# A change to a kernel

A Trainium2 kernel in Tile. Each change is traced through the code before it is run; then its result is given, and at the end why.

## The inputs

From the reference program:

~~~python
D_MODEL = 1024
BATCH = 1
SEQ = 256
DEPTH = 2
N_A = DEPTH // 2
N_B = DEPTH - N_A
HEAD_DIM = 64
MEM_LEN = 256
N_MEM_HEADS = 4
MEM_WIDTH = N_MEM_HEADS * HEAD_DIM
MIX_WIDTH = D_MODEL - MEM_WIDTH
CONV_CH = MIX_WIDTH
CONV_WIDTH = 31
N_FOX_HEADS = MIX_WIDTH // HEAD_DIM
D_FF = 2816
FFN_CONV_WIDTH = 3
BLOCK_Q = 128
RMS_EPS = 1e-6
LN_EPS = 1e-5
N_A_2 = DEPTH // 2
N_B_2 = DEPTH - N_A_2
PLE_DIM = 256
EPS = 1e-6
NEG = -1e30
BIG = 1e30
RET_HEADS = D_MODEL // 256
RET_QK_DIM = D_MODEL // RET_HEADS
RET_V_DIM = 2 * RET_QK_DIM
RET_QK_W = RET_HEADS * RET_QK_DIM
RET_V_W = RET_HEADS * RET_V_DIM
RET_CHUNK = 128
ROPE_BASE = 10000.0
NSA_DK = 128
NSA_DV = 128
NSA_W = 2 * D_MODEL
NSA_HEADS = NSA_W // NSA_DV
NSA_GROUPS = 4
NSA_HPG = NSA_HEADS // NSA_GROUPS
NSA_KV_W = NSA_GROUPS * NSA_DK
CMP_LEN = 32
CMP_STRIDE = 16
CMP_HIDDEN = 256
SEL_BLOCK = 64
N_SEL = 16
WIN = 512
Q_BLOCK = 128
_drawn_inputs = setup_inputs
def setup_inputs(seed=0):
    out = dict(first_inputs(seed))
    for name, value in second_inputs(seed + 1).items():
        if name != "x":
            out[name + "_2"] = value
    return out
def setup_inputs(seed=0):
    import zlib
    import numpy as np
    out = dict(_drawn_inputs(seed))
    spreads = {}
    factors = {'b_glu': 3.452,
     'ln_b': 3.761,
     'g_mem': 8.0,
     'ret_norm_2': 3.12,
     'ret_gn_2': 6.287,
     'kv_norm_2': 8.0,
     'cmp_pe_k_2': 8.0,
     'cmp_pe_v_2': 60.202,
     'nsa_norm_2': 8.0,
     'ple_norm_2': 42.734,
     'final_norm_2': 7.985}
    for name, (base, spread) in spreads.items():
        noise = np.random.default_rng([zlib.crc32(name.encode()), seed]).standard_normal(out[name].shape)
        drawn = base * np.exp(spread * noise) if base else spread * noise
        out[name] = __import__('jax').numpy.asarray(drawn.astype(out[name].dtype))
    for name, factor in factors.items():
        out[name] = (out[name] * factor).astype(out[name].dtype)
    return out
~~~

## The kernel

This version passes the check below. Parts that the changes do not touch are left out, as marked.

~~~python
from contextlib import ExitStack
import numpy as np
import concourse.bass as bass
import concourse.tile as tile
from concourse import mybir
from concourse._compat import with_exitstack
F32 = mybir.dt.float32
F32R = mybir.dt.float32r
AF = mybir.ActivationFunctionType
OP = mybir.AluOpType
AX = mybir.AxisListType
P = 128
T = 256
D = 1024
KD = D // P
NFF = 2816 // P
UNIT = 1024
NEG = -1e30
WBUFS = 6
LOOK = 4 * UNIT + 768
NSLOTS = 45
LATE = 7
NDEF = 5
ORDER = ["g0", "g1", "c0", "q", "g2", "c1", "M", "k0", "g3", "c2", "a", "g4", "c3", "g5", "c4", "c5", "e0", "k1", "L"]
NATIVE = ("a", "ag", "qm0_", "dg", "mk", "mv", "em0_")
GROUP = 4
GAPS = {"pg1_0": 512, "qm1_0": 512, "rg0_0": 512, "dn1_0": 512, "wo1_0": 512, "up1_0": 512}
XNORM = 2
LNACT = ((0, 1),)
YB = 4
ONEMEAN = ("ffn0", "ffn1")
RTB = 2
CMP = ["kc", "ks", "kw", "w1k", "vc", "vs", "w1v", "vw"]
EMB = 1
FEED1 = 1
TOKPOS = 2
NSCALE = 0
LOS = [("wo0_g", 1, 0), ("up0_0", 0, 0), ("up0_4", 4, 0), ("dn0_0", 5, 2), ("qm1_0", 5, 1),
       ("vb0", 4, 0), ("kb0", 3, 2), ("wo1_0", 2, 0), ("up1_0", 3, 1), ("dn1_0", 7, 5),
       ("rq0_0", 7, 1), ("ro0", 8, 4), ("pg0_0", 6, 2), ("kc0", 3, 0), ("w1k", 0, 0),
       ("vc0", 4, 2), ("ng0", 2, 1), ("pg1_0", 5, 2), ("em1_0", 5, 1)]
NLOAD = 1
XDVE = (1, 3, 5, 7)
PART = {"wo1_": (6, 7), "ro": (6, 12), "no": (2, 12)}
NPE = (5, 5, 5, 5, 5, 5)
NACT = (8, 9, 9, 9, 9, 8)
def _fm(w, order=None):
    k, n = w.shape
    a = w.reshape(k // P, P, n // P, P)
    if order is not None:
        a = a[order]
    return [a[:, :, c, :].transpose(1, 0, 2).reshape(P, k) for c in range(n // P)]
def _tm(w):
    k, n = w.shape
    return w.reshape(k // P, P, n).transpose(1, 0, 2).reshape(P, -1)
class Layout:
    def __init__(self):
        self.off, self.width = {}, {}
        self.gap, self.native = {}, set()
        self.n = 0
        self.parts = []
    def add(self, name, width, arr=None):
        self.off[name], self.width[name] = self.n, width
        self.n += width
        if arr is not None:
            assert arr.shape == (P, width), (name, arr.shape, width)
            self.parts.append(arr)
def weight_stream(I):
    L = Layout()
    def add(name, arr):
        gap = -L.n % UNIT if name == "wo0_g" else GAPS.get(name, 0)
        if gap:
            L.add(f"gap {name}", gap, np.zeros((P, gap), np.float32))
        L.gap[name] = gap
        if name.rstrip("0123456789") in NATIVE or name[:2] in ("mk", "mv"):
            L.native.update(range(L.n // UNIT, (L.n + arr.shape[1] - 1) // UNIT + 1))
        L.add(name, arr.shape[1], arr)
    wa = _fm(I["w_in_a"][0])
    kv = []
    for l in range(2):
        wm = I["w_mem_kv"][l]
        kv.append(_fm(wm[:, :256]) + [_tm(wm[:, 256:])])
    def glu(c):
        add(f"a{c}", wa[c])
        add(f"ag{c}", wa[6 + c])
    def conv(c):
        w = I["w_dw_a"][0]
        d = np.zeros((P, NPE[c], P), np.float32)
        if not NPE[c]:
            return
        for j in range(NPE[c]):
            d[np.arange(P), j, np.arange(P)] = w[j, P * c:P * c + P]
        add(f"dg{c}", d.reshape(P, -1))
    def mem_kv(l):
        for nm, a in zip((f"mk{l}_0", f"mk{l}_1", f"mv{l}"), kv[l]):
            add(nm, a)
    for op in ORDER:
        if op[0] == "e":
            for c, a in enumerate(_fm(I["ple_w_emb_2"][int(op[1])])):
                add(f"em{op[1]}_{c}", a)
        elif op[0] == "g":
            glu(int(op[1]))
        elif op[0] == "c":
            conv(int(op[1]))
        elif op[0] == "k":
            mem_kv(int(op[1]))
        elif op == "q":
            add("qm0_0", wa[12])
            add("qm0_1", wa[13])
    mem_first = [6, 7, 0, 1, 2, 3, 4, 5]
    def out(nm, w, order=None):
        n, kp = PART[nm]
        ch = _fm(w, order)
        for c in range(n):
            add(f"{nm}{c}", ch[c][:, :P * kp])
        for c in range(n):
            add(f"{nm}{c}b", ch[c][:, P * kp:])
        for c in range(n, KD):
            add(f"{nm}{c}", ch[c])
    ch = _fm(I["w_out"][0], mem_first)
    g = np.stack([c.reshape(P, KD, P) for c in ch[:GROUP]], axis=2)
    add("wo0_g", g.reshape(P, -1))
    for c in range(GROUP, KD):
        add(f"wo0_{c}", ch[c])
    ffn_stream(add, I, 0)
    wk = I["w_kvf"]
    wb = _fm(I["w_in_b"][0])
    for c in range(2):
        add(f"qm1_{c}", wb[6 + c])
    add("vb0", _tm(np.ascontiguousarray(wk[:, 768:1280])))
    add("vb1", _tm(np.ascontiguousarray(wk[:, 1280:1536])))
    kk = _fm(np.ascontiguousarray(wk[:, :768]))
    for c in range(6):
        add(f"kb{c}", kk[c])
# ... lines 135 to 137 left out
    r = I["ret_w_in_2"][0]
    rq, rk, rv, rg = _fm(r[:, :1024]), _fm(r[:, 1024:2048]), r[:, 2048:4096], _fm(r[:, 4096:])
    for h in range(4):
        for c in range(2):
# ... lines 142 to 151 left out
    for nm in CMP:
        if nm in ("kc", "ks", "kw", "vc"):
            for c, a in enumerate(_fm(six[("kc", "vc", "ks", "", "kw").index(nm)])):
                add(f"{nm}{c}", a)
        elif nm in ("vs", "vw"):
            add(nm, _tm(six[3 if nm == "vs" else 5]))
        else:
            add(nm, _tm(I["cmp_w1_k_2" if nm == "w1k" else "cmp_w1_v_2"]))
    wn = I["nsa_w_in_2"][0]
    nq, ng = _fm(wn[:, :2048]), _fm(wn[:, 2048:4096])
    for h in range(4):
        add(f"nq{h}", nq[h])
    for p in range(8):
        for h in (2 * p, 2 * p + 1):
            add(f"ng{h}", ng[h])
        if p < 6:
            for h in (2 * p + 4, 2 * p + 5):
                add(f"nq{h}", nq[h])
    out("no", I["nsa_w_out_2"][0])
    ple_stream(add, I, 1)
    pad = -L.n % UNIT
    if pad:
        add("pad", np.zeros((P, pad), np.float32))
    return L
def ffn_stream(add, I, l):
    up, dn = _fm(I["w_up"][l]), _fm(I["w_down"][l])
    for c in range(NFF):
        add(f"up{l}_{c}", up[c])
        add(f"uv{l}_{c}", up[NFF + c])
    for c in range(KD):
        add(f"dn{l}_{c}", dn[c])
def ple_stream(add, I, l):
    em, ga = _fm(I["ple_w_emb_2"][l]), _fm(I["ple_w_gate_2"][l])
    for c in range(KD):
        if f"e{l}" not in ORDER:
            add(f"em{l}_{c}", em[c])
        add(f"pg{l}_{c}", ga[c])
def params(I):
    L = Layout()
    def cols(name, v):
        v = np.asarray(v).reshape(-1)
        n = -(-v.size // P)
        a = np.zeros((n * P,), np.float32)
        a[:v.size] = v
        L.add(name, n, a.reshape(n, P).T)
    cols("g_mix0", I["g_mix"][0])
    cols("b_glu", I["b_glu"][0])
    L.add("ident", P, np.eye(P, dtype=np.float32))
    L.add("early", 0)
    cols("g_mem", I["g_mem"])
    cols("b_dw_a", I["b_dw_a"][0])
    w = I["w_dw_a"][0].reshape(31, 6, P)
    L.add("w_dw_a", 186, w.transpose(2, 1, 0).reshape(P, 186))
    L.add("mid", 0)
    cols("g_mix1", I["g_mix"][1])
    for l in range(2):
        cols(f"g_ffn{l}", I["g_ffn"][l])
    for nm in ("g_kv", "g_final", "kv_norm_2", "final_norm_2"):
        cols(nm, I[nm])
    cols("ret_norm", I["ret_norm_2"][0])
    cols("nsa_norm", I["nsa_norm_2"][0])
    for l in range(2):
        cols(f"ple_norm{l}", I["ple_norm_2"][l])
    cols("ln_g", I["ln_g"][0])
    cols("ln_b", I["ln_b"][0])
    for l in range(2):
        w = I["w_dw_f"][l].reshape(3, 2 * NFF, P)
        L.add(f"w_dw_f{l}", 6 * NFF, w.transpose(2, 1, 0).reshape(P, 6 * NFF))
        cols(f"b_dw_f{l}", I["b_dw_f"][l])
    bf = np.zeros(P, np.float32)
    bf[0:6], bf[32:38] = I["b_f"][0::2], I["b_f"][1::2]
    cols("b_f", bf)
    cols("ret_gn", I["ret_gn_2"][0])
    L.add("pe_k", 32, I["cmp_pe_k_2"].T)
    L.add("pe_v", 32, I["cmp_pe_v_2"].T)
    return L
def constants():
    L = Layout()
# ... lines 230 to 250 left out
def rope_decay():
    half = 128
    f32 = np.float32
    inv = np.power(f32(10000.0), -np.arange(half, dtype=f32) / f32(half)).astype(f32)
    ang = (np.arange(T, dtype=f32)[:, None] * inv[None, :]).astype(f32).astype(np.float64)
    cs = np.concatenate([np.cos(ang).T, np.sin(ang).T], axis=1).astype(np.float32)
# ... lines 257 to 259 left out
    for h in range(4):
        d = np.where(n >= m, np.exp(np.maximum(n - m, 0) * lg[h]) / 16.0, 0.0)
        dd.append(d.reshape(2, P, T).transpose(1, 0, 2).reshape(P, 2 * T))
    return cs, np.concatenate(dd, axis=1).astype(np.float32)
def small_weights(I):
    L = Layout()
    wf = np.zeros((D, 38), np.float32)
    wf[:, 0:6], wf[:, 32:38] = I["w_kvf"][:, 1536::2], I["w_kvf"][:, 1537::2]
    L.add("f", 304, _tm(wf))
    L.add("bg", 384, _tm(np.ascontiguousarray(I["nsa_w_in_2"][0][:, 4096:])))
    L.add("w2k", 256, _tm(I["cmp_w2_k_2"]))
    L.add("w2v", 256, _tm(I["cmp_w2_v_2"]))
    return L
def _chunks_t(a):
    t, d = a.shape
    return np.ascontiguousarray(a.T.reshape(d // P, P, t).transpose(1, 0, 2).reshape(P, -1))
class Slots:
    def __init__(self, pool, n):
        self.free, self.n = [], 0
        self.add(pool, n)
        self.low = n
    def add(self, pool, n):
        self.free += [pool.tile([P, 512], F32R, name=f"slot{i}") for i in range(self.n, self.n + n)]
        self.n += n
    def get(self):
        t = self.free.pop(0)
        self.low = min(self.low, len(self.free))
        return t
    def put(self, *ts):
        self.free.extend(ts)
class Split:
    def __init__(self, slot):
        self.slot = slot
        self.hi = slot[:, 0:256]
        self.lo = slot[:, 256:512]
@with_exitstack
def block_kernel(ctx, tc, A, out, WL, PL, CL, SL, stop=None, dbg=None):
    nc = tc.nc
    pe, act, dve, pool = nc.tensor, nc.scalar, nc.vector, nc.gpsimd
    const = ctx.enter_context(tc.tile_pool(name="const", bufs=1))
    wraw = ctx.enter_context(tc.tile_pool(name="wraw", bufs=4))
    wspl = ctx.enter_context(tc.tile_pool(name="wspl", bufs=WBUFS))
    fp = ctx.enter_context(tc.tile_pool(name="fp", bufs=2))
    tiny = ctx.enter_context(tc.tile_pool(name="tiny", bufs=4))
    dram = ctx.enter_context(tc.tile_pool(name="dram", bufs=1, space=bass.MemoryType.DRAM))
    psum = ctx.enter_context(tc.tile_pool(name="psum", bufs=1, space=bass.MemoryType.PSUM))
    slots = Slots(const, NSLOTS - LATE)
    cnt = [0]
    def name(p="t"):
        cnt[0] += 1
        return f"{p}{cnt[0]}"
    NBANK = {"acc": 3, "s": 2, "pt": 2, "o": 1}
    WIDE = ("acc", "acc", "acc", "s", "s", "pt", "pt")
    wide = [True, 0, ("acc", "acc", "pt", "acc", "pt")]
    def bank(tag=None):
        if tag is None:
            tag = "acc"
            if wide[0]:
                tag = wide[2][wide[1] % len(wide[2])]
                wide[1] += 1
        return psum.tile([P, 512], F32, tag=tag, name=name(tag), bufs=NBANK[tag])
    def f1(tag="f", w=256, bufs=8):
        return fp.tile([P, w], F32, tag=tag, name=name(tag), bufs=bufs)
# ... lines 323 to 326 left out
    def phase(nm):
        phases.close()
        if nm == "ffn0":
            slots.add(late.enter_context(tc.tile_pool(name="late", bufs=1)), LATE)
        cur[0] = phases.enter_context(tc.tile_pool(name=nm, bufs=1))
    def g1(tag, w=256, bufs=1):
        return cur[0].tile([P, w], F32, tag=tag, name=name(tag), bufs=bufs)
    def tn(w=2, rows=P):
        return tiny.tile([rows, w], F32, tag=f"tn{w}", name=name("tn"))
    def f32(ap):
        return ap.bitcast(F32)
    one = const.tile([P, 1], F32, name="one")
    pool.memset(one, 1.0)
    act.activation(one, one, AF.Tanh)
    par = const.tile([P, PL.n], F32, name="par")
    early = PL.off["early"]
    nc.sync.dma_start(par[:, 0:early], A["par"][:, 0:early])
    xall = const.tile([P, KD * T], F32, name="xall")
    x = [xall[:, T * k:T * k + T] for k in range(KD)]
    def pcol(nm, c=0):
        o = PL.off[nm] + c
        return par[:, o:o + 1]
    ws = A["ws"]
    NU = ws.shape[0]
    raw, whi, wlo = {}, {}, {}
    state = {"dma": 0, "split": 0, "next": 0}
    lo_from = [(WL.off[nm] // UNIT, n, ph) for nm, n, ph in LOS]
    def lo_on_pool(i):
        u, n, ph = [a for a in lo_from if a[0] <= i][-1]
        return n and (i - u) % n == ph
    def load(n):
        while state["dma"] < min(n, NU):
            i = state["dma"]
            if i in WL.native:
                raw[i] = wspl.tile([P, UNIT], F32, tag=("whi", "wlo")[i % 2], name=f"wf{i}")
            else:
                raw[i] = wraw.tile([P, UNIT], F32, tag="raw", name=f"raw{i}")
            nc.sync.dma_start(raw[i], ws[i])
            state["dma"] += 1
    def advance(off):
        u = off // UNIT
        ahead = (off + LOOK) // UNIT
        load(ahead + 4 if ahead else 1)
        while state["split"] < NU and state["split"] <= ahead:
            i = state["split"]
            if i in WL.native:
                state["split"] += 1
                continue
            whi[i] = wspl.tile([P, UNIT], F32R, tag="whi", name=f"whi{i}")
            wlo[i] = wspl.tile([P, UNIT], F32R, tag="wlo", name=f"wlo{i}")
            act.copy(whi[i], raw[i])
            on_pool = lo_on_pool(i)
            eng = pool if on_pool else dve
            eng.tensor_tensor(wlo[i], raw[i], f32(whi[i]), op=OP.subtract)
            state["split"] += 1
        for d in (raw, whi, wlo):
            for i in [i for i in d if i < u]:
                del d[i]
    def wblk(nm, o, n):
        off = WL.off[nm] + o
        assert off == state["next"] + (WL.gap[nm] if o == 0 else 0), nm
        state["next"] = off + n
        advance(off)
        u, c = divmod(off, UNIT)
        if u in WL.native:
            return raw[u][:, c:c + n], None
        return whi[u][:, c:c + n], wlo[u][:, c:c + n]
    tok = [xall[:, D * tt:D * tt + D] for tt in range(2)]
    for i in range(3):
        if i == TOKPOS:
            load(1)
        if i < 2:
            nc.sync.dma_start(tok[i], A["xtok"][i])
    load(NLOAD)
    mid = PL.off["mid"]
    nc.sync.dma_start(par[:, early:mid], A["par"][:, early:mid])
    advance(-LOOK)
    cst = const.tile([P, CL.n], F32, name="cst")
    def ccol(nm, n):
        o = CL.off[nm]
        return cst[:, o:o + n]
    ident = par[:, PL.off["ident"]:PL.off["ident"] + P]
    ones = const.tile([P, P], F32, name="ones")
    pool.memset(ones, 1.0)
    mhalf = const.tile([P, 2], F32, name="mhalf")
    pool.memset(mhalf, -0.5)
    def mm3(ps, ahi, alo, bhi, blo, start, stop):
        pe.matmul(ps, lhsT=ahi, rhs=bhi, start=start, stop=False)
        pe.matmul(ps, lhsT=ahi, rhs=blo, start=False, stop=False)
        pe.matmul(ps, lhsT=alo, rhs=bhi, start=False, stop=stop)
    def pv(ps, terms, start=True, stop=True):
        n = len(terms)
        for i, (ah, al, bh, bl) in enumerate(terms):
            pe.matmul(ps, lhsT=ah, rhs=bh, start=start and i == 0, stop=False)
            pe.matmul(ps, lhsT=al, rhs=bh, start=False, stop=False)
        for i, (ah, al, bh, bl) in enumerate(terms):
            pe.matmul(ps, lhsT=ah, rhs=bl, start=False, stop=stop and i == n - 1)
    def proj(ps, nm, X, start=True, stop=True):
        for k, s in enumerate(X):
            hi, lo = wblk(nm, P * k, P)
            if lo is None:
                pe.matmul(ps, lhsT=hi, rhs=s, start=start and k == 0, stop=stop and k == len(X) - 1)
                continue
            mm3(ps, hi, lo, s.hi, s.lo, start and k == 0, stop and k == len(X) - 1)
    def proj_tm(pss, nm, X, n):
        for k in range(len(X)):
            hi, lo = wblk(nm, n * k, n)
            for tt in range(2):
                c = slice(P * tt, P * tt + P)
                if lo is None:
                    pe.matmul(pss[tt], lhsT=X[k][:, c], rhs=hi, start=k == 0, stop=k == len(X) - 1)
                    continue
                pe.matmul(pss[tt], lhsT=X[k].hi[:, c], rhs=hi, start=k == 0, stop=False)
                pe.matmul(pss[tt], lhsT=X[k].hi[:, c], rhs=lo, start=False, stop=False)
                pe.matmul(pss[tt], lhsT=X[k].lo[:, c], rhs=hi, start=False, stop=k == len(X) - 1)
    def split(src, hi, lo):
        act.copy(hi, src)
        dve.tensor_tensor(lo, src, f32(hi), op=OP.subtract)
    def new_split(src):
        s = Split(slots.get())
        split(src, s.hi, s.lo)
        return s
    def scaled_split(src, col, eng=act):
        s = Split(slots.get())
        if eng is act:
            act.activation(s.hi, src, AF.Copy, scale=col)
        else:
            eng.tensor_scalar(s.hi, src, col, None, op0=OP.mult)
        dve.scalar_tensor_tensor(s.lo, src, col, f32(s.hi), op0=OP.mult, op1=OP.subtract)
        return s
    def free(*ss):
        for s in ss:
            slots.put(s.slot)
    class Rms:
        def __init__(self, name):
            self.name, self.acc, self.last = name, None, None
        def feed(self, src, col=None):
            if self.last is not None:
                pool.tensor_tensor(self.acc, self.acc, self.last, op=OP.add)
            first = self.acc is None
            q = f1("sqa", bufs=2) if first else f1("sq", bufs=3)
            if col is None:
                act.activation(q, src, AF.Square)
            else:
                act.activation(q, src, AF.Square, scale=col)
            if first:
                self.acc = q
            else:
                self.last = q
        def mean(self):
            if self.name in ONEMEAN and self.last is not None:
                pool.tensor_tensor(self.acc, self.acc, self.last, op=OP.add)
                self.last = None
            ps = bank("o")
            for tt in range(2):
                c = slice(P * tt, P * tt + P)
                one = self.last is None
                pe.matmul(ps[:, tt:tt + 1], lhsT=self.acc[:, c], rhs=ones[:, 0:1], start=True, stop=one)
                if not one:
                    pe.matmul(ps[:, tt:tt + 1], lhsT=self.last[:, c], rhs=ones[:, 0:1], start=False, stop=True)
            return ps[:, 0:2]
        def col(self, eps=1e-6):
            v = tn()
            dve.tensor_scalar(v, self.mean(), 1.0 / D, eps, op0=OP.mult, op1=OP.add)
            return rsqrt(v)
    def rsqrt(v, w=2):
        r = tn(w)
        pool.tensor_tensor(r, v, mhalf[:, 0:w], op=OP.pow)
        return r
    def spread(cols, keep=None, both=False):
        dg = f1("dg", 256, bufs=1)
        for tt in range(2):
            dve.tensor_scalar(dg[:, P * tt:P * tt + P], ident, cols[:, tt:tt + 1], None, op0=OP.mult)
        ps = bank("o")
        pe.matmul(ps[:, 0:256], lhsT=ones, rhs=dg, start=True, stop=True)
        rb = f1("rb", bufs=3) if keep is None else g1(keep)
        act.copy(rb, ps[:, 0:256])
        return (rb, ps[:, 0:256]) if both else rb
    def transpose(o, i):
        pe.transpose(o, i, ident)
    def residual(ps, k):
        dve.tensor_tensor(x[k], ps, x[k], op=OP.add)
    done = []
    def dump(nm, ap):
        if dbg is not None and nm in dbg:
            nc.sync.dma_start(dbg[nm], ap)
    SC64 = 0.125
    phase("conv")
    def token_stats(t, junk, ss, tt):
        c = ss[:, tt:tt + 1]
        act.activation(junk, t, AF.Square, accum_out=c)
        dve.tensor_scalar(c, c, 1.0 / D, 1e-6, op0=OP.mult, op1=OP.add)
        pool.tensor_tensor(c, c, mhalf[:, 0:1], op=OP.pow)
        return c
    r0 = tn()
    junk = wraw.tile([P, UNIT], F32, tag="raw", name="junk")
    for tt in range(2):
        r = token_stats(tok[tt], junk, r0, tt)
        if tt == XNORM:
            act.activation(tok[tt], tok[tt], AF.Copy, scale=r)
        else:
            dve.tensor_scalar(tok[tt], tok[tt], r, None, op0=OP.mult)
    X = []
    for k in range(KD):
        ps = bank()[:, 0:256]
        for tt in range(2):
            transpose(ps[:, P * tt:P * tt + P], tok[tt][:, P * k:P * k + P])
        t = g1("xf", bufs=8)
        if k in XDVE:
            dve.tensor_scalar(t, ps, pcol("g_mix0", k), None, op0=OP.mult)
        else:
            act.activation(t, ps, AF.Copy, scale=pcol("g_mix0", k))
        X.append(t)
    bgh = const.tile([P, 12], F32, name="bgh")
    o = PL.off["b_glu"]
    dve.tensor_scalar(bgh, par[:, o:o + 12], 0.5, None, op0=OP.mult)
    def scaled_chunk(ps, rb):
        t = f1()
        dve.tensor_tensor(t, ps, rb, op=OP.mult)
        return t
    def mem_k(l, c):
        ps = bank()[:, 0:256]
        proj(ps, f"mk{l}_{c}", M)
        k = pad_slots()
        pad_split(scaled_chunk(ps, rbm), k)
        return k
    def mem_v(l):
        V = []
        b2 = [bank()[:, 0:256], bank()[:, 0:256]]
        proj_tm(b2, f"mv{l}", M, 256)
        for tt in range(2):
            v = Split(slots.get())
            act.activation(v.hi, b2[tt], AF.Copy, scale=rmk[:, tt:tt + 1])
            dve.scalar_tensor_tensor(v.lo, b2[tt], rmk[:, tt:tt + 1], f32(v.hi), op0=OP.mult, op1=OP.subtract)
            V.append(v)
        return V
    def pad_slots():
        ss = [Split(slots.get()) for _ in range(2)]
        for e, t in enumerate(ss):
            pool.memset(f32(t.slot[64 - 64 * e:128 - 64 * e, :]), 0.0)
        return ss
    def pad_split(src, ss):
        for e, t in enumerate(ss):
            r = slice(64 * e, 64 * e + 64)
            split(src[r, :], t.hi[r, :], t.lo[r, :])
    def pair_split(ops):
        s = Split(slots.get())
        for e in range(2):
            r = slice(64 * e, 64 * e + 64)
            split(ops[r, 256 * e:256 * e + 256], s.hi[r, :], s.lo[r, :])
        return s
    def mem_attention(l, Q, K, V, tag="s"):
        O = []
        for p in range(2):
            ops = bank("o")
            for s in range(2):
                sb = bank(tag)
                for tt in range(2):
                    c = slice(P * tt, P * tt + P)
                    mm3(sb[:, 256 * tt:256 * tt + 256], Q[p].hi[:, c], Q[p].lo[:, c],
                        K[p][s].hi, K[p][s].lo, True, True)
                mx, sm, nb = tn(), tn(), tn()
                dve.tensor_reduce(mx, sb.rearrange("q (t k) -> q t k", t=2), axis=AX.X, op=OP.max)
                dve.tensor_scalar(nb, mx, -SC64, None, op0=OP.mult)
                pt = f1("p", 512, bufs=2)
                for tt in range(2):
                    act.activation(pt[:, 256 * tt:256 * tt + 256], sb[:, 256 * tt:256 * tt + 256], AF.Exp,
                                   bias=nb[:, tt:tt + 1], scale=SC64, accum_out=sm[:, tt:tt + 1])
                rc = tn()
                dve.reciprocal(rc, sm)
                for tt in range(2):
                    dve.tensor_scalar(pt[:, 256 * tt:256 * tt + 256], pt[:, 256 * tt:256 * tt + 256],
                                      rc[:, tt:tt + 1], None, op0=OP.mult)
                pb = bank("pt")
                for tt in range(2):
                    for kt in range(2):
                        transpose(pb[:, 256 * kt + P * tt:256 * kt + P * tt + P],
                                  pt[:, 256 * tt + P * kt:256 * tt + P * kt + P])
                hi, lo = slots.get(), slots.get()
                split(pb, hi, lo)
                vc = slice(P * p, P * p + P)
# ... lines 608 to 610 left out
                slots.put(hi, lo)
            O.append(pair_split(ops))
        return O
    def mem_q(l, X, rb):
        Q = []
        for c in range(2):
            ps = bank()[:, 0:256]
            proj(ps, f"qm{l}_{c}", X)
            Q.append(new_split(ps if rb is None else scaled_chunk(ps, rb)))
        return Q
    y = []
    def glu(c):
        pa, pg = bank()[:, 0:256], bank()[:, 0:256]
        proj(pa, f"a{c}", X)
        proj(pg, f"ag{c}", X)
        v = g1("vp", 286, bufs=2)
        pool.memset(v[:, 0:30], 0.0)
        tg, ta = f1(), f1()
        act.activation(tg, pg, AF.Tanh, bias=bgh[:, 6 + c:7 + c], scale=0.5)
        act.activation(ta, pa, AF.Identity, bias=bgh[:, c:c + 1], scale=0.5)
        dve.scalar_tensor_tensor(v[:, 30:286], tg, 1.0, ta, op0=OP.add, op1=OP.mult)
        return v
    def conv31(c, v):
        def w(j):
            return pcol("w_dw_a", 31 * c + j)
        ps = bank("s")[:, 0:256]
        for j in range(NPE[c]):
            pe.matmul(ps, lhsT=wblk(f"dg{c}", P * j, P)[0], rhs=v[:, j:j + 256], start=j == 0, stop=j == NPE[c] - 1)
        ja = 31 - NACT[c]
        acc, acc2 = g1("y", bufs=YB), g1("cvc", bufs=2)
        act.activation(acc2, v[:, ja:ja + 256], AF.Identity, scale=w(ja), bias=pcol("b_dw_a", c))
        for j in range(ja + 1, 31):
            t = g1("cvt", bufs=2)
            act.activation(t, v[:, j:j + 256], AF.Copy, scale=w(j))
            pool.tensor_tensor(acc2, acc2, t, op=OP.add)
        for j in range(NPE[c], ja):
            dve.scalar_tensor_tensor(ps, v[:, j:j + 256], w(j), ps, op0=OP.mult, op1=OP.add)
        dve.tensor_tensor(acc, ps, acc2, op=OP.add)
        y.append(acc)
        if c % 2:
            pb = bank()
            for tt in range(2):
# ... lines 653 to 655 left out
                dve.bn_stats(bst[tt][:, c // 2, :], pb[:, 256 * tt:256 * tt + 256])
            yn.append(xall[:, 256 * (c - 1):256 * (c + 1)])
            if c < 5:
                act.copy(yn[-1], pb)
                pb = yn[-1]
            yt.append(pb)
    M, Km = [], []
    rmk = const.tile([P, 2], F32, name="rmk")
    def mem_in():
        nonlocal rbm
        for tt in range(2):
            t = wraw.tile([P, UNIT], F32, tag="raw", name=name("tok"))
            nc.sync.dma_start(t, A["mtok"][tt])
            token_stats(t, t, rmk, tt)
        rbm = spread(rmk, keep="rbm")
        for k in range(KD):
            mk = g1("mem", bufs=8)
            nc.sync.dma_start(mk, A["memt"][:, T * k:T * k + T])
            act.activation(mk, mk, AF.Copy, scale=pcol("g_mem", k))
            M.append(mk)
        nc.sync.dma_start(par[:, mid:PL.n], A["par"][:, mid:PL.n])
        nc.sync.dma_start(cst, A["cst"])
    rbm = None
    bst = [tiny.tile([P, 3, 6], F32, tag="bst", name=name("bst"), bufs=2) for _ in range(2)]
    Y, yt, yn = [], [], []
    def layer_norm():
        mv = tn(4)
        for tt in range(2):
            dve.bn_aggr(mv[:, 2 * tt:2 * tt + 2], bst[tt])
        mvv = mv.rearrange("p (t a) -> p t a", a=2)
        ve, nm = tn(), tn()
        dve.tensor_scalar(ve, mvv[:, :, 1], 1e-5, None, op0=OP.add)
        rl = rsqrt(ve)
        dve.scalar_tensor_tensor(nm, mvv[:, :, 0], -1.0, rl, op0=OP.mult, op1=OP.mult)
        for j in range(3):
            for tt in range(2):
                o, i = (t[:, 256 * tt:256 * tt + 256] for t in (yn[j], yt[j]))
                r, n = rl[:, tt:tt + 1], nm[:, tt:tt + 1]
                if (j, tt) in LNACT:
                    act.activation(o, i, AF.Identity, scale=r, bias=n)
                else:
                    dve.tensor_scalar(o, i, r, n, op0=OP.mult, op1=OP.add)
            for c in (2 * j, 2 * j + 1):
                ps = bank()[:, 0:256]
                for tt in range(2):
                    o = 256 * tt + P * (c % 2)
                    transpose(ps[:, P * tt:P * tt + P], yn[j][:, o:o + P])
                t = f1()
                act.activation(t, ps, AF.Silu, scale=pcol("ln_g", c), bias=pcol("ln_b", c))
                Y.append(new_split(t))
        for k in range(0, KD, 2):
            nc.sync.dma_start(xall[:, T * k:T * k + 2 * T], A["xt"][:, T * k:T * k + 2 * T])
    def load_p(l, native=False):
        E = []
        for c in range(2):
            t = f1()
            nc.sync.dma_start(t, A["pt"][:, 512 * l + 256 * c:512 * l + 256 * c + 256])
            E.append(t if native else new_split(t))
        return E
    def ple_emb(l):
        E = load_p(l, native=True)
        emb[l] = dram.tile([P, KD * T], F32, name=f"emb{l}")
        for o in range(0, KD, 2):
            ps = bank()
            for e in range(2):
                proj(ps[:, T * e:T * e + T], f"em{l}_{o + e}", E)
            t = g1("em", 512, bufs=EMB)
            act.copy(t, ps)
            nc.sync.dma_start(emb[l][:, T * o:T * o + 512], t)
    emb = {}
    vs = {}
    for op in ORDER:
        if op[0] == "e":
            ple_emb(int(op[1]))
        elif op[0] == "g":
            vs[op[1]] = glu(int(op[1]))
        elif op[0] == "c":
            conv31(int(op[1]), vs.pop(op[1]))
        elif op == "M":
            mem_in()
        elif op == "q":
            Qm = mem_q(0, X, None)
        elif op == "L":
            layer_norm()
        elif op[0] == "k":
            l = int(op[1])
            Km, Vm = [mem_k(l, 0), mem_k(l, 1)], mem_v(l)
        elif op == "a":
            Om = mem_attention(0, Qm, Km, Vm, "acc")
            free(*Qm, *Km[0], *Km[1], *Vm)
    wide[2] = WIDE
    def out_part(nm, o, H):
        ps = bank()[:, 0:256]
        proj(ps, f"{nm}{o}", H[:PART[nm][1]], stop=False)
        return ps
    def out_proj(nm, H, gains, stats, held=None):
        G = [[] for _ in gains]
        n, kp = PART.get(nm, (0, 0))
        held = held or []
        for o in range(KD):
            if n == 0 and o < len(held):
                ps = held[o]
            elif o < n:
                if o == 0:
                    for a in range(len(held), n):
                        held.append(out_part(nm, a, H))
                ps = held[o]
                proj(ps, f"{nm}{o}b", H[kp:], start=False)
            else:
                ps = bank()[:, 0:256]
                proj(ps, f"{nm}{o}", H)
            residual(ps, o)
            if not FEED1:
                for i, g in enumerate(gains):
                    G[i].append(scaled_split(x[o], pcol(g, o) if isinstance(g, str) else g[:, o:o + 1]))
            for s, g in stats:
                s.feed(x[o], None if g is None else pcol(g, o))
            if FEED1:
                for i, g in enumerate(gains):
                    G[i].append(scaled_split(x[o], pcol(g, o) if isinstance(g, str) else g[:, o:o + 1]))
        return G
    def ffn(l, X, st, gains, stats):
# ... lines 778 to 780 left out
        w, b = f"w_dw_f{l}", f"b_dw_f{l}"
        def half(nm, c, ch, nrm):
            ps = bank()[:, 0:256]
            proj(ps, f"{nm}{l}_{c}", XN if nrm else X)
            u = ps
            if not nrm:
                u = f1()
                dve.tensor_tensor(u, ps, rb, op=OP.mult)
            a = g1("ca", bufs=4)
            act.activation(a, u, AF.Identity, scale=pcol(w, 3 * ch + 2), bias=pcol(b, ch))
            dve.scalar_tensor_tensor(a[:, 1:256], u[:, 0:255], pcol(w, 3 * ch + 1), a[:, 1:256], op0=OP.mult, op1=OP.add)
            dve.scalar_tensor_tensor(a[:, 2:256], u[:, 0:254], pcol(w, 3 * ch), a[:, 2:256], op0=OP.mult, op1=OP.add)
            return a
        rb = spread(st.col())
        XN = []
        for c in range(NFF):
            nrm = c >= NDEF
            if c and not nrm:
                per = KD // (NDEF - 1)
                for k in range(per * (c - 1), per * c):
                    t = f1()
                    dve.scalar_tensor_tensor(t, x[k], pcol(f"g_ffn{l}", k), rb, op0=OP.mult, op1=OP.mult)
                    XN.append(new_split(t))
            if c == NDEF:
                free(*X)
            g = half("up", c, c, nrm)
            s = g1("cs", bufs=2)
            act.activation(s, g, AF.Silu)
            v = half("uv", c, NFF + c, nrm)
            t = g1("ch", bufs=2)
            dve.tensor_tensor(t, s, v, op=OP.mult)
            h.append(new_split(t))
        free(*XN)
        G = out_proj(f"dn{l}_", h, gains, stats)
# ... lines 815 to 817 left out
    held = [bank()[:, 0:256] for _ in range(GROUP)]
    for k, h in enumerate(Om + Y):
        for c, ps in enumerate(held):
            hi, lo = wblk("wo0_g", P * (GROUP * k + c), P)
            mm3(ps, hi, lo, h.hi, h.lo, k == 0, k == KD - 1)
    (X,) = out_proj("wo0_", Om + Y, ["g_ffn0"], [(st, None)], held)
    free(*Om, *Y)
# ... lines 825 to 830 left out
    r1k = const.tile([P, 2], F32, name="r1k")
    dve.tensor_copy(r1k, r1)
    Qm = mem_q(1, X, rb1)
    XK = [scaled_split(x[k], pcol("g_kv", k)) for k in range(KD)]
    def small(nm):
        o, n = SL.off[nm], SL.width[nm]
        t = f1("p", 512, bufs=2)[:, 0:n]
        nc.sync.dma_start(t, A["sw"][:, o:o + n])
        hi, lo = slots.get(), slots.get()
        split(t, hi[:, 0:n], lo[:, 0:n])
        return hi, lo
    phase("fox")
    wf = small("f")
    FR = 38
    psf = bank()
    for k in range(KD):
        c = slice(FR * k, FR * k + FR)
        mm3(psf[0:FR, 0:256], wf[0][:, c], wf[1][:, c], XK[k].hi, XK[k].lo, k == 0, k == KD - 1)
    slots.put(*wf)
    z = f1()
    dve.tensor_tensor(z[0:FR, :], psf[0:FR, 0:256], rb1[0:FR, :], op=OP.mult)
    dve.tensor_scalar(z[0:FR, :], z[0:FR, :], pcol("b_f")[0:FR, :], None, op0=OP.add)
    za, zl = f1(), f1()
    act.activation(za[0:FR, :], z[0:FR, :], AF.Abs)
    act.activation(za[0:FR, :], za[0:FR, :], AF.Exp, scale=-1.0)
    act.activation(za[0:FR, :], za[0:FR, :], AF.Ln, bias=1.0)
    dve.scalar_tensor_tensor(zl[0:FR, :], z[0:FR, :], 0.0, za[0:FR, :], op0=OP.min, op1=OP.subtract)
    onesT = const.tile([FR, T], F32, name="onesT")
    pool.memset(onesT, 1.0)
    cl = f1()
    dve.tensor_tensor_scan(cl[0:FR, :], onesT, zl[0:FR, :], 0.0, op0=OP.mult, op1=OP.add)
    c8s, ch = slots.get(), slots.get()
    pool.memset(f32(c8s), 0.0)
    act.activation(ch[0:FR, 0:256], cl[0:FR, :], AF.Copy, scale=-8.0)
    c8 = c8s.rearrange("p (t e k) -> p t e k", t=2, e=2)
    for e in range(2):
        r = slice(32 * e, 32 * e + 6)
        hv, cv = (t.rearrange("p (t k) -> p t k", t=2) for t in (f32(ch[r, 0:256]), cl[r, :]))
        act.copy(c8[0:6, :, e, :], hv)
        dve.scalar_tensor_tensor(c8[32:38, :, e, :], cv, -8.0, hv, op0=OP.mult, op1=OP.subtract)
    slots.put(ch)
    pickr = const.tile([P, 6], F32R, name="pickr")
    act.copy(pickr, ccol("pick", 6))
    causal = ccol("causal", P)
    wide[0] = False
    Om = mem_attention(1, Qm, Km, Vm)
    free(*Qm, *Km[0], *Km[1], *Vm)
    VB = [[], []]
    for i, n in ((0, 512), (1, 256)):
        b2 = [bank()[:, 0:n], bank()[:, 0:n]]
        proj_tm(b2, f"vb{i}", XK, n)
        for tt in range(2):
            hi, lo = slots.get(), slots.get()
            act.activation(hi[:, 0:n], b2[tt], AF.Copy, scale=r1k[:, tt:tt + 1])
            dve.scalar_tensor_tensor(lo[:, 0:n], b2[tt], r1k[:, tt:tt + 1], f32(hi[:, 0:n]), op0=OP.mult, op1=OP.subtract)
            VB[tt].append((hi, lo))
    PT = [slots.get() for _ in range(3)]
    QB, OB = {}, []
    kpad = [(slots.get(), slots.get()) for _ in range(2)]
    def kview(t):
        return t.rearrange("p (t e k) -> p t e k", t=2, e=2)
# ... lines 892 to 895 left out
    def fox_qk(p):
        ps = bank()[:, 0:256]
        proj(ps, f"kb{p}", XK)
        t = scaled_chunk(ps, rb1).rearrange("p (t k) -> p t k", t=2)
        for e in range(2):
            r = slice(64 * e, 64 * e + 64)
            split(t[r], *(kview(a)[r, :, e, :] for a in kpad[p % 2]))
        ps = bank()[:, 0:256]
        proj(ps, f"qb{p}", X)
        QB[p] = new_split(scaled_chunk(ps, rb1))
    def fox_pair(p):
        Q, (kh, kl) = QB[p], kpad[p % 2]
        pick = pickr[:, p:p + 1].broadcast_to([P, P])
        s0, s1 = bank("s")[:, 0:256], bank("s")
        for tt, o in enumerate((s0, s1)):
            n = 256 * tt + 256
            c = slice(P * tt, P * tt + P)
            pe.matmul(o, lhsT=pick, rhs=c8s[:, 0:n], start=True, stop=False)
            mm3(o, Q.hi[:, c], Q.lo[:, c], kh[:, 0:n], kl[:, 0:n], False, True)
        yield
        v0 = s0.rearrange("p (e k) -> p e k", e=2)
# ... lines 917 to 923 left out
        dve.tensor_scalar(nb, mx, -SC64, None, op0=OP.mult)
        pa, pb = g1("pa", 256, bufs=2), f1("p", 512, bufs=2)
        p0 = pa.rearrange("p (e k) -> p e k", e=2)
        p1 = pb.rearrange("p (t e k) -> p e t k", t=2, e=2)
# ... lines 928 to 959 left out
    def step(g):
        try:
            next(g)
            return True
        except StopIteration:
            return False
# ... lines 966 to 984 left out
    gfr = const.tile([P, KD], F32, name="gfr")
# ... lines 986 to 994 left out
    rr = const.tile([P, 2], F32, name="rr")
# ... lines 996 to 1022 left out
    YR = []
    def ret_head(h):
        Q = rotary("rq", h)
        K = rotary("rk", h)
# ... lines 1027 to 1031 left out
        V = []
# ... lines 1033 to 1043 left out
        pt = f1("p", 512, bufs=2)
        dve.tensor_tensor(pt, sb, dm, op=OP.mult)
# ... lines 1046 to 1048 left out
        G = []
        def gate(c):
            ps = bank()[:, 0:256]
            proj(ps, f"rg{h}_{c}", X)
            t = scaled_chunk(ps, rbr)
            g = g1("rg", bufs=4)
            act.activation(g, t, AF.Silu)
            G.append(g)
# ... lines 1057 to 1059 left out
        for nt in range(2):
# ... lines 1061 to 1064 left out
            bs = tiny.tile([P, 6], F32, tag="bs6", name=name("bs"))
# ... lines 1066 to 1101 left out
    def ple(l, X, st, gains, stats, then=None):
        E = [] if l in emb else load_p(l)
        rb = None
        G = [[] for _ in gains]
# ... lines 1106 to 1132 left out
    XN, XK = ple(0, X, st, ["nsa_norm", "kv_norm_2"], [st1])
# ... lines 1134 to 1137 left out
    r3k = const.tile([P, 2], F32, name="r3k")
    dve.tensor_copy(r3k, r3)
    def cmp_in(nm, pe_nm):
# ... lines 1141 to 1146 left out
        S = []
# ... lines 1148 to 1162 left out
    KH = [(slots.get(), slots.get()) for _ in range(4)]
    def keys(nm, o):
        for g in range(4):
            ps = bank()[:, 0:256]
            proj(ps, f"{nm}{g}", XK)
            t = scaled_chunk(ps, rb3)
            tv = t.rearrange("p (t k) -> p t k", t=2)
            hv, lv = (KH[g][j].rearrange("p (t b) -> p t b", t=2)[:, :, o:o + P] for j in range(2))
            split(tv, hv, lv)
    def cmp_hidden(S, nm):
        ps = bank()
# ... lines 1174 to 1193 left out
    def kcw(g, j):
        return kcp[g // 2][j][:, 256 * (g % 2):256 * (g % 2) + 224]
    def cmp_keys(S):
        HK = cmp_hidden(S, "w1k")
        w2 = small("w2k")
        ps = bank()[:, 0:60]
# ... lines 1200 to 1210 left out
    VN = {}
    def values(b, nm):
        if not VN:
            VN.update({(g, tt): Split(slots.get()) for g in range(4) for tt in range(2)})
        b2 = [bank(), bank()]
        proj_tm(b2, nm, XK, 512)
        for tt in range(2):
            for g in range(4):
                hi, lo = (t[:, P * b:P * b + P] for t in (VN[g, tt].hi, VN[g, tt].lo))
                src = b2[tt][:, P * g:P * g + P]
                act.activation(hi, src, AF.Copy, scale=r3k[:, tt:tt + 1])
                dve.scalar_tensor_tensor(lo, src, r3k[:, tt:tt + 1], f32(hi), op0=OP.mult, op1=OP.subtract)
    vt = f1("sqa", bufs=2)[0:60, 0:P]
    def cmp_values(S):
        HV = cmp_hidden(S, "w1v")
        w2 = small("w2v")
        ps = bank()[0:60, 0:128]
        for c in range(2):
            wc = slice(P * c, P * c + P)
            mm3(ps, HV[:, 60 * c:60 * c + 60], HV[:, 128 + 60 * c:188 + 60 * c], w2[0][:, wc], w2[1][:, wc],
                c == 0, c == 1)
        slots.put(HV, *w2)
        act.copy(vt, ps)
# ... lines 1234 to 1253 left out
    VC = (slots.get(), slots.get())
# ... lines 1255 to 1269 left out
    bg = const.tile([P, 2, 48], F32, name="bgate")
# ... lines 1271 to 1274 left out
    QN, YN = {}, []
    class Half:
        def __init__(self, hi, lo, e):
            self.hi, self.lo = (t[:, 256 * e:256 * e + 256] for t in (hi, lo))
            self.slot = lo if e else hi
    def pair_of(src):
        hi, lo = slots.get(), slots.get()
        split(src, hi, lo)
        return [Half(hi, lo, e) for e in range(2)]
    def two(m):
        return m.unsqueeze(1).broadcast_to([P, 2, 256])
    def nsa_pair_in(nm, p, tag, bufs):
        ps = bank()
        for e in range(2):
            proj(ps[:, 256 * e:256 * e + 256], f"{nm}{2 * p + e}", XN)
        t = g1(tag, 512, bufs=bufs)
        dve.tensor_tensor(t.rearrange("p (e q) -> p e q", e=2), ps.rearrange("p (e q) -> p e q", e=2), two(rb3),
                          op=OP.mult)
        return t
    def nsa_q(p):
        t = nsa_pair_in("nq", p, "nq", 1)
        QN[2 * p], QN[2 * p + 1] = pair_of(t)
    pcz = [const.tile([P, 2, 4, 32], F32, name=f"pcz{i}") for i in range(1)]
    for t in pcz:
        pool.memset(t, 0.0)
    PCT = {}
    cmask, cvalid = ccol("cmask", 30), ccol("cvalid", 30)
    def bcast(m):
        return m.rearrange("p (t n) -> p t n", t=2).unsqueeze(2).broadcast_to([P, 2, 4, 15])
    def nsa_cmp(g):
# ... lines 1305 to 1317 left out
        mx, sm, rc = (tiny.tile([P, 2, 4], F32, tag="c8", name=name("c8"), bufs=6) for _ in range(3))
# ... lines 1319 to 1337 left out
    GN = {}
    def nsa_gate(p):
        zt = nsa_pair_in("ng", p, "ng", 3)
        th = g1("th", 512)
        act.activation(th, zt, AF.Tanh, scale=0.5)
        dve.scalar_tensor_tensor(zt, th, 1.0, zt, op0=OP.add, op1=OP.mult)
        GN[p] = zt
    def scale(t, col):
        if NSCALE:
            pool.tensor_scalar(t, t, col, 1.0, op0=OP.mult, op1=OP.mult)
        else:
            dve.tensor_scalar(t, t, col, None, op0=OP.mult)
    def nsa_pair(p):
        g = p // 2
        i0 = 2 * (p % 2)
        Q = [QN[2 * p], QN[2 * p + 1]]
# ... lines 1354 to 1402 left out
        V = [[[t[:, P * (1 - b):P * (1 - b) + P] for t in (VN[g, kt].hi, VN[g, kt].lo)] for kt in range(2)]
# ... lines 1404 to 1455 left out
    def final_gain(k):
        t = g1("xg", bufs=8)
        act.activation(t, x[k], AF.Copy, scale=pcol("final_norm_2", k))
        xg.append(t)
# ... lines 1460 to 1471 left out
def pack(inputs):
    I = {k: np.asarray(v) for k, v in inputs.items()}
# ... lines 1474 to 1492 left out
def kernel(**inputs):
    import concourse.bacc as bacc
    from concourse.bass_utils import run_bass_kernel_spmd
    arrays, layouts = pack(inputs)
    nc = bacc.Bacc("TRN2", target_bir_lowering=False, num_devices=1)
    aps = {k: nc.dram_tensor(k, a.shape, mybir.dt.from_np(a.dtype), kind="ExternalInput").ap() for k, a in arrays.items()}
    out = nc.dram_tensor("out", (P, KD * T), F32, kind="ExternalOutput").ap()
    with tile.TileContext(nc, schedule_with_timeline_sim=True) as tc:
        block_kernel(tc, aps, out, *layouts)
    r = run_bass_kernel_spmd(nc, [arrays], core_ids=[0])
    o = r.results[0]["out"]
    return np.ascontiguousarray(o.reshape(P, KD, T).transpose(2, 1, 0).reshape(1, T, D))
~~~

## The check

Each version is built for the chip and then run in the instruction-level simulator with its race detector on. The run must end, and the outputs must be finite and agree with the reference within bounds. A version can fail by a data race, a semaphore race, a deadlock, NaN or inf, wrong values, a read of memory that it has not written, or a refusal by the build. The simulator fills memory that was never written with NaN and refuses most reads of bytes that still belong to an earlier tile. Tile gives a tile its slot at its first write; tiles of one tag take their slots in the order in which the code first writes them, while other ready work may be reordered; a deadlock over slots is found when the kernel is built.

## Change 1, to the kernel above

~~~diff
--- before.py
+++ after.py
@@ -21,7 +21,8 @@
 NSLOTS = 45
 LATE = 7
 NDEF = 5
-ORDER = ["g0", "g1", "c0", "q", "g2", "c1", "M", "k0", "g3", "c2", "a", "g4", "c3", "g5", "c4", "c5", "e0", "k1", "L"]
+ORDER = ["e0a", "g0", "g1", "c0", "g2", "c1", "g3", "c2", "g4", "c3", "g5", "c4", "q", "c5", "M", "k0", "e0b", "a", "k1",
+         "L"]
 NATIVE = ("a", "ag", "qm0_", "dg", "mk", "mv", "em0_")
 GROUP = 4
 GAPS = {"pg1_0": 512, "qm1_0": 512, "rg0_0": 512, "dn1_0": 512, "wo1_0": 512, "up1_0": 512}
@@ -33,7 +34,7 @@
 CMP = ["kc", "ks", "kw", "w1k", "vc", "vs", "w1v", "vw"]
 EMB = 1
 FEED1 = 1
-TOKPOS = 2
+TOKPOS = 3
 NSCALE = 0
 LOS = [("wo0_g", 1, 0), ("up0_0", 0, 0), ("up0_4", 4, 0), ("dn0_0", 5, 2), ("qm1_0", 5, 1),
        ("vb0", 4, 0), ("kb0", 3, 2), ("wo1_0", 2, 0), ("up1_0", 3, 1), ("dn1_0", 7, 5),
@@ -43,7 +44,7 @@
 XDVE = (1, 3, 5, 7)
 PART = {"wo1_": (6, 7), "ro": (6, 12), "no": (2, 12)}
 NPE = (5, 5, 5, 5, 5, 5)
-NACT = (8, 9, 9, 9, 9, 8)
+NACT = (10, 11, 11, 11, 11, 10)
 def _fm(w, order=None):
     k, n = w.shape
     a = w.reshape(k // P, P, n // P, P)
@@ -56,7 +57,7 @@
 class Layout:
     def __init__(self):
         self.off, self.width = {}, {}
-        self.gap, self.native = {}, set()
+        self.gap, self.native, self.last = {}, set(), True
         self.n = 0
         self.parts = []
     def add(self, name, width, arr=None):
@@ -65,14 +66,20 @@
         if arr is not None:
             assert arr.shape == (P, width), (name, arr.shape, width)
             self.parts.append(arr)
+def half(op):
+    return range(0, KD // 2) if op[2] == "a" else range(KD // 2, KD)
+def is_native(name):
+    return name.rstrip("0123456789") in NATIVE or name[:2] in ("mk", "mv")
 def weight_stream(I):
     L = Layout()
     def add(name, arr):
-        gap = -L.n % UNIT if name == "wo0_g" else GAPS.get(name, 0)
+        native = is_native(name)
+        gap = -L.n % UNIT if native != L.last else GAPS.get(name, 0)
+        L.last = native
         if gap:
             L.add(f"gap {name}", gap, np.zeros((P, gap), np.float32))
         L.gap[name] = gap
-        if name.rstrip("0123456789") in NATIVE or name[:2] in ("mk", "mv"):
+        if native:
             L.native.update(range(L.n // UNIT, (L.n + arr.shape[1] - 1) // UNIT + 1))
         L.add(name, arr.shape[1], arr)
     wa = _fm(I["w_in_a"][0])
@@ -96,8 +103,9 @@
             add(nm, a)
     for op in ORDER:
         if op[0] == "e":
-            for c, a in enumerate(_fm(I["ple_w_emb_2"][int(op[1])])):
-                add(f"em{op[1]}_{c}", a)
+            em = _fm(I["ple_w_emb_2"][int(op[1])])
+            for c in half(op):
+                add(f"em{op[1]}_{c}", em[c])
         elif op[0] == "g":
             glu(int(op[1]))
         elif op[0] == "c":
@@ -183,7 +191,7 @@
 def ple_stream(add, I, l):
     em, ga = _fm(I["ple_w_emb_2"][l]), _fm(I["ple_w_gate_2"][l])
     for c in range(KD):
-        if f"e{l}" not in ORDER:
+        if f"e{l}a" not in ORDER:
             add(f"em{l}_{c}", em[c])
         add(f"pg{l}_{c}", ga[c])
 def params(I):
@@ -397,6 +405,9 @@
             load(1)
         if i < 2:
             nc.sync.dma_start(tok[i], A["xtok"][i])
+    e0 = [f1("sq", bufs=3) for c in range(2)]
+    for c in range(2):
+        nc.sync.dma_start(e0[c], A["pt"][:, T * c:T * c + T])
     load(NLOAD)
     mid = PL.off["mid"]
     nc.sync.dma_start(par[:, early:mid], A["par"][:, early:mid])
@@ -518,6 +529,17 @@
         dve.tensor_scalar(c, c, 1.0 / D, 1e-6, op0=OP.mult, op1=OP.add)
         pool.tensor_tensor(c, c, mhalf[:, 0:1], op=OP.pow)
         return c
+    emb = {0: dram.tile([P, KD * T], F32, name="emb0")}
+    def emb_in(o, tag=None):
+        ps = bank(tag)
+        for e in range(2):
+            proj(ps[:, T * e:T * e + T], f"em0_{o + e}", e0)
+        return ps
+    def emb_out(o, ps):
+        t = g1("em", 512, bufs=EMB)
+        act.copy(t, ps)
+        nc.sync.dma_start(emb[0][:, T * o:T * o + 512], t)
+    first = [(o, emb_in(o, "s")) for o in half("e0a")[::2]]
     r0 = tn()
     junk = wraw.tile([P, UNIT], F32, tag="raw", name="junk")
     for tt in range(2):
@@ -537,6 +559,8 @@
         else:
             act.activation(t, ps, AF.Copy, scale=pcol("g_mix0", k))
         X.append(t)
+    for o, ps in first:
+        emb_out(o, ps)
     bgh = const.tile([P, 12], F32, name="bgh")
     o = PL.off["b_glu"]
     dve.tensor_scalar(bgh, par[:, o:o + 12], 0.5, None, op0=OP.mult)
@@ -705,28 +729,18 @@
                 Y.append(new_split(t))
         for k in range(0, KD, 2):
             nc.sync.dma_start(xall[:, T * k:T * k + 2 * T], A["xt"][:, T * k:T * k + 2 * T])
-    def load_p(l, native=False):
+    def load_p(l):
         E = []
         for c in range(2):
             t = f1()
             nc.sync.dma_start(t, A["pt"][:, 512 * l + 256 * c:512 * l + 256 * c + 256])
-            E.append(t if native else new_split(t))
+            E.append(new_split(t))
         return E
-    def ple_emb(l):
-        E = load_p(l, native=True)
-        emb[l] = dram.tile([P, KD * T], F32, name=f"emb{l}")
-        for o in range(0, KD, 2):
-            ps = bank()
-            for e in range(2):
-                proj(ps[:, T * e:T * e + T], f"em{l}_{o + e}", E)
-            t = g1("em", 512, bufs=EMB)
-            act.copy(t, ps)
-            nc.sync.dma_start(emb[l][:, T * o:T * o + 512], t)
-    emb = {}
     vs = {}
     for op in ORDER:
-        if op[0] == "e":
-            ple_emb(int(op[1]))
+        if op[0] == "e" and op[2] == "b":
+            for o in half(op)[::2]:
+                emb_out(o, emb_in(o))
         elif op[0] == "g":
             vs[op[1]] = glu(int(op[1]))
         elif op[0] == "c":
~~~

### Trace

1. The diff, in order.
 - `ORDER`: the embedding projection is cut into `e0a` (first) and `e0b` (after `k0`); `M`, `k0` and `a` move behind the convolutions, and `q` behind `c4`. This touches the stream offsets, the `whi`/`wlo`/`raw` tags and the PSUM rotation.
 - `TOKPOS` 3: `load(1)` leaves the token loop.
 - `NACT`: more ScalarE taps, fewer VectorE taps.
 - `Layout.last`, `half`, `is_native`, and the gap rule in `add`.
 - Stream: `em0_` chunks go in by halves; `ple_stream` tests `e{l}a`.
 - `e0`: two `sq` tiles loaded by DMA.
 - `emb`, `emb_in`, `emb_out`, `first`: two `s` banks, tag `em`, the DRAM tile.
 - `first` is drained after the X loop; `load_p` loses `native`; `ple_emb` and `emb = {}` go; the dispatch changes.

2. Stream layout. `em0_c` is 256 columns, so `e0a` fills 0 to 1024. Six `g` ops add 12288, six `c` ops 6*640 = 3840, and `q` 2048. `M` therefore stands at 19200, `k0` ends at 23296, `e0b` at 24320, `k1` at 28416. `L.last = True` and `em0_0` is native, so there is no gap at 0. The first non-native name is `wo0_g`, with gap -28416 % 1024 = 256, giving offset 28672 (unit 28). After that every printed name is non-native, so `GAPS.get(name, 0)` applies. `em0_3`.rstrip of digits is `em0_`, which is in `NATIVE`. `em1_` is not, and `"e1a" not in ORDER` still adds it in `ple_stream`, so `("em1_0", 5, 1)` in `LOS` resolves.

3. Does consumption follow the stream? `assert off == state["next"] + ...` would stop the build. `first` takes o = 0 (em0_0, em0_1) and o = 2 (em0_2, em0_3), ending at 1024. The loop then meets `e0a`: `op[2] == "b"` is false, and it matches none of `g`, `c`, `M`, `q`, `L`, `k`, `a`. Next is `g0` with `a0` at 1024. `e0b` takes o = 4 and 6 after `mv0`, at 23296. The orders agree.

4. First loads. The loop over i issues only the two `tok` DMAs; `load(NLOAD)` then brings unit 0. `advance(-LOOK)` has ahead 0, calls `load(1)` and skips unit 0's split as native. `emb_in(0)` runs `advance(0)`: ahead = 4864//1024 = 4, `load(8)`, so `whi` holds 0, 2, 4, 6 and `wlo` holds 1, 3, 5, 7, four of six slots each.

5. Who writes `e0` before it is read? `nc.sync.dma_start(e0[c], A["pt"][:, T * c:T * c + T])` writes columns 0-255 and 256-511, the slice the old `load_p(0)` read. Both tiles come from tag `sq`, width 256, `bufs=3`, and stay live until `e0b`. Could the third `sq` slot run out meanwhile? The printed user is `Rms.feed`, called from `out_proj` after the ORDER loop, once `e0` has had its last read. This closes.

6. The early banks. `emb_in(o, "s")` takes both `s` banks. Each holds two groups of 256 columns; the second group's `start` clears the bits of the whole bank. By the Trainium skill's PSUM page that clears bits, not data, and the first group is already complete, so its sums stand. `act.copy(t, ps)` reads 512 fp32 columns, one bank. `conv31` wants `bank("s")` only after `for o, ps in first: emb_out(o, ps)`, so neither bank is still needed. Between them the X loop uses only `acc` and `pt`.

7. `emb_out`: tag `em` with `bufs=1` is opened in phase `conv`; the second copy waits for the first DMA. That DMA waits on matmuls fed by unit 0 and `e0`, both issued earlier on the same queue, so there is no cycle. The columns `T*o` for o = 0, 2, 4, 6 cover 2048 of `emb[0]`. `emb` holds key 0 before `ple` asks `l in emb`.

8. Rotation of bare `bank()` calls over ("acc","acc","pt","acc","pt"). X uses indices 0-7, g0 8-9, g1 10-11, g2 12-13, c1's `pb` 14, g3 15-16, g4 17-18, c3's `pb` 19, g5 20-21, q 22-23, c5's `pb` 24. 24 % 5 = 4, so c5's bank is `pt`. It is not copied out (`if c < 5`) and lives until `layer_norm`. In the old order it was index 28, an `acc`. So one `pt` bank is left for k0, e0b, a, k1. Does that suffice?
 - k0: 25 acc, 26 acc, then the pair 27 pt and 28 acc.
 - e0b: 29 pt, copied before 30 acc.
 - a: `sb` from `acc`, `pb = bank("pt")` one at a time, emptied by `split(pb, hi, lo)`; the omitted lines follow that split.
 - k1: 31 acc, 32 pt, then the pair 33 acc and 34 pt.
 - L: 35 acc, 36 acc, 37 pt, 38 acc, 39 pt, 40 acc; each is emptied by its `Silu`.
 No moment in code order needs two more `pt` banks, and Tile draws slots from a free pool. No wait cycle follows.

9. Raw tag at the moved `M`. The last `dg5` block is at 19072: ahead 23, `load(27)`, all native. `junk` and the two memory-token tiles therefore precede every weight tile of tag `raw`. In k0 at 23040 ahead is 27 and `load(31)` opens units 28-30. In e0b at 24192 `load(32)` brings unit 31, then unit 28 splits. `whi` then holds 28 and at most 18, 20, 22, 24, 26: six, with 16 long consumed. `wlo` has 19 to 27 odd plus 28: six. At ahead 32 (unit 27) `whi` has 26 and 28-32, six again. All fit.

10. Reads that `M` feeds. It now loads `par[:, mid:]` and `cst` after c5. Before it, the printed code reads `g_mix0`, `b_glu`, `ident` (early) and `b_dw_a`, `w_dw_a` (between early and mid). `ln_g`, `ln_b` are read in `L`, after. `rbm` and `rmk` are first read in k0, after `M`. `X` tiles (`xf`, 8 buffers) last until `q`.

11. `conv31`: c0 has ja = 21, others such as c1 ja = 20. PE does taps 0-4, VectorE 5 to ja-1, ScalarE ja to 30, so all 31 once. `vp` has two buffers; g1 before c0, g2 after c0, up to g5 before c4 leave two live. `q` between c4 and c5 uses none.

12. Slots: q 2, k0 4 + 2, attention 2 temporary and 2 results, then `free`, k1 6, Y 6. Well below 38.

13. Names: `half` inside `ffn` is local to it, so module `half(op)` is what the ORDER loop reaches in the printed lines. `load_p(1)` keeps its split path.

14. Later rotation: the count before `WIDE` is 41, not 43. The `wo0_g` four become pt, acc, acc, acc, within 2 and 3. Any seven consecutive fit. Cases mixing explicit `s`/`pt` banks in `ret_head` and `nsa_pair` lie partly in omitted lines and are left open.

15. Weighing: the riskiest new access is the c5 bank held in `pt` across k0, e0b, a and k1; step 8's list, with `split(pb, hi, lo)` emptying each attention bank, closes it. No printed line gives a fault, so the forecast is that the version should pass, with the shifted later rotation as the remaining doubt.

Verdict before the run: it passes the check (chance of passing: 84 in 100).

### Result

The version passed the check. It also gave the right result on a Trainium2 chip.

## Why change 1 passed

A near version was refused by the build:

~~~text
ValueError: Not enough space for pool "conv" with 29.25 kb per partition, max_allocated=0 in MemoryType.SB. There was 28.3125 kb per partition left
  Pool allocated at kernel.py:339
  line 1512, in kernel: block_kernel(tc, aps, out, *layouts)
~~~

From that version to this one:

~~~diff
--- before.py
+++ after.py
@@ -406,6 +406,7 @@
         if i < 2:
             nc.sync.dma_start(tok[i], A["xtok"][i])
-    e0 = const.tile([P, 2 * T], F32, name="e0")
-    nc.sync.dma_start(e0, A["pt"][:, 0:2 * T])
+    e0 = [f1("sq", bufs=3) for c in range(2)]
+    for c in range(2):
+        nc.sync.dma_start(e0[c], A["pt"][:, T * c:T * c + T])
     load(NLOAD)
     mid = PL.off["mid"]
@@ -529,4 +530,15 @@
         pool.tensor_tensor(c, c, mhalf[:, 0:1], op=OP.pow)
         return c
+    emb = {0: dram.tile([P, KD * T], F32, name="emb0")}
+    def emb_in(o, tag=None):
+        ps = bank(tag)
+        for e in range(2):
+            proj(ps[:, T * e:T * e + T], f"em0_{o + e}", e0)
+        return ps
+    def emb_out(o, ps):
+        t = g1("em", 512, bufs=EMB)
+        act.copy(t, ps)
+        nc.sync.dma_start(emb[0][:, T * o:T * o + 512], t)
+    first = [(o, emb_in(o, "s")) for o in half("e0a")[::2]]
     r0 = tn()
     junk = wraw.tile([P, UNIT], F32, tag="raw", name="junk")
@@ -548,4 +560,6 @@
             act.activation(t, ps, AF.Copy, scale=pcol("g_mix0", k))
         X.append(t)
+    for o, ps in first:
+        emb_out(o, ps)
     bgh = const.tile([P, 12], F32, name="bgh")
     o = PL.off["b_glu"]
@@ -723,20 +737,9 @@
             E.append(new_split(t))
         return E
-    def ple_emb(l, chunks):
-        if l not in emb:
-            emb[l] = dram.tile([P, KD * T], F32, name=f"emb{l}")
-        E = [e0[:, T * c:T * c + T] for c in range(2)]
-        for o in chunks[::2]:
-            ps = bank()
-            for e in range(2):
-                proj(ps[:, T * e:T * e + T], f"em{l}_{o + e}", E)
-            t = g1("em", 512, bufs=EMB)
-            act.copy(t, ps)
-            nc.sync.dma_start(emb[l][:, T * o:T * o + 512], t)
-    emb = {}
     vs = {}
     for op in ORDER:
-        if op[0] == "e":
-            ple_emb(int(op[1]), half(op))
+        if op[0] == "e" and op[2] == "b":
+            for o in half(op)[::2]:
+                emb_out(o, emb_in(o))
         elif op[0] == "g":
             vs[op[1]] = glu(int(op[1]))
~~~

The point that the message names is SBUF space when `phase("conv")` opens its pool. By the printed tags that pool holds `xf` 8 KiB, `rbm` 1, `mem` 8, `vp` 2.25 (286 fp32 is 1144 bytes, taken as 1152, twice), `y` 4, `cvc` 2, `cvt` 2 and `em` 2: 29.25 KiB, the message's figure. The change leaves all of these as they were.

What keeps room for it is `e0 = [f1("sq", bufs=3) for c in range(2)]`. The tag `sq` already exists at width 256 and `bufs=3` for `Rms.feed`. Tiles of one tag share its slots, so the embedding input adds no bytes to `fp`. The loan is safe in time: the last read of `e0` is in `e0b`, and the printed call of `feed` comes later, in `out_proj`.

The near version used `const.tile([P, 2 * T], F32, name="e0")`: 512 fp32, 2 KiB per partition in a pool that stays open throughout. It left 28.3125 KiB against 29.25, short by 0.9375 KiB. Giving back those 2 KiB makes 30.3125, which leaves 1.0625 KiB spare.

The deciding rule is the allocator's, shown by the message: a pool must fit in what is left of the partition when it opens. The version passed in the simulator and, separately, gave the right result on the chip.

The trace in hindsight. The forecast was right. Step 5 came nearest, counting `sq` slots and their lifetime, but no step asked what `e0` costs in bytes, so the tight resource was not tested.

Step 9 is false twice. "In k0 at 23040 ahead is 27 and `load(31)` opens units 28-30": unit 28 opens at 20736, 29 at 21760 and 30 at 22784. "In e0b at 24192 `load(32)` brings unit 31": that happens at 23808. Its tag counts still fit.

Step 10 is false in one point: `rmk` is not first read in k0. `mem_in` itself reads it, in `token_stats` and in `spread(rmk, keep="rbm")`. Those reads stand inside `M` after the writes they need, so the order still holds.

Step 8's rotation recounts correctly: c5's bank is index 24, `pt`. Steps 8 and 14 touched left-out lines; the result settles the rotation doubt step 14 left open.

To carry over. When a change keeps an input on chip for longer, add its bytes to the pool that holds it and compare with what each pool opened later, while that one stays open, needs; reusing an existing tag of the same width and `bufs` costs no space, and its slots are free in time when that tag's other users come after the last read.
